# A change to a kernel

A Trainium2 kernel in Tile. Each change is traced through the code before it is run; then its result is given, and at the end why.

## The inputs

From the reference program:

~~~python
D_MODEL = 1024
BATCH = 1
SEQ = 512
DEPTH = 1
DEC_BATCH = 8
DEC_SEQ = 8
PAST_LEN = 4096
PAGE_SIZE = 128
HEAD_DIM = 64
D_RWKV = D_MODEL // 2
N_RWKV_HEADS = D_RWKV // HEAD_DIM
D_CONV = D_MODEL // 4
CONV_WIDTH = 31
D_XATTN = D_MODEL // 4
N_XATTN_HEADS = 4
XATTN_HEAD_DIM = D_XATTN // N_XATTN_HEADS
N_MEM = 256
LORA_DECAY = 64
LORA_A = 64
LORA_G = 160
D_SHIFT = 3 * D_RWKV + LORA_DECAY + LORA_A + LORA_G
N_BRANCH = 3
D_IN = D_SHIFT + 2 * D_CONV + D_XATTN + N_BRANCH * D_MODEL
D_FF = 2816
RMS_EPS = 1e-6
LN_EPS = 1e-5
GN_EPS = 64e-5
kernel_name = 'hybrid_rwkv7_conformer_conv_memxattn_macaron_step'
_first_inputs = setup_inputs
_narrow_inputs = setup_inputs
~~~

The reference program's inputs, by name, type and shape:

~~~text
x_prompt: float32 [1, 512, 1024]
mem_prompt: float32 [1, 256, 1024]
x_sample: float32 [8, 8, 1024]
state_wkv: float32 [1, 8, 8, 64, 64]
state_shift: float32 [1, 8, 1824]
state_conv: float32 [1, 8, 30, 256]
cache_mem_k: float32 [1, 8, 256, 4, 64]
cache_mem_v: float32 [1, 8, 256, 4, 64]
ffn1_norm: float32 [1, 1024]
ffn1_w_up: float32 [1, 1024, 5632]
ffn1_w_down: float32 [1, 2816, 1024]
mix_norm: float32 [1, 1024]
w_in: float32 [1, 1024, 5664]
mu_shift: float32 [1, 1824]
w0: float32 [1, 512]
w_decay_up: float32 [1, 64, 512]
a0: float32 [1, 512]
w_a_up: float32 [1, 64, 512]
w_g_up: float32 [1, 160, 512]
k_k: float32 [1, 512]
k_a: float32 [1, 512]
r_k: float32 [1, 8, 64]
gn_g: float32 [1, 512]
gn_b: float32 [1, 512]
w_rwkv_out: float32 [1, 512, 1024]
glu_b: float32 [1, 512]
conv_w: float32 [1, 31, 256]
conv_b: float32 [1, 256]
conv_ln_g: float32 [1, 256]
conv_ln_b: float32 [1, 256]
w_conv_out: float32 [1, 256, 1024]
w_mem_kv: float32 [1, 1024, 512]
w_xattn_out: float32 [1, 256, 1024]
w_o: float32 [1, 1024, 1024]
ffn2_norm: float32 [1, 1024]
ffn2_w_up: float32 [1, 1024, 5632]
ffn2_w_down: float32 [1, 2816, 1024]
final_norm: float32 [1024]
~~~

## The kernel

This version passes the check below. Parts that the changes do not touch are left out, as marked.

~~~python
from contextlib import ExitStack
import concourse.bass as bass
import concourse.tile as tile
from concourse import mybir
F32 = mybir.dt.float32
F32R = mybir.dt.float32r
AF = mybir.ActivationFunctionType
ALU = mybir.AluOpType
AX = mybir.AxisListType
PSUM = bass.MemoryType.PSUM
DRAM = bass.MemoryType.DRAM
D = 1024
SEQ = 512
NB = 8
TS = 8
N = SEQ + NB * TS
H = N // 2
FF = 2816
NF = FF // 128
FGROUPS = (8, 8, 6)
PLAN = ("A0 P0 I0 Y3 G0 J0 P1 B0 Y1 I1 X2 Y1 X2 J1 P2 B1 "
        "X1 I2 X2 C0 Y3 P3 J2 B2 X1 Z1 I3 Z3 J3 B3 Z4")
PADN = 8 * 65 + 8 * 9
GRP = 11
NPROB = 36
_COLS = {}
_NCOL = 0
# ... lines 28 to 32 left out
_CC = {"ident": 0, "ones": 128, "bd": 256, "cen": 384, "mp": 512, "ms": 640, "bm": 768, "eye": 776}
_NCC = 776 + GRP * 32
def _q8(t, q):
    return t.rearrange("p (b q) -> p b q", q=q)
class _Builder:
    def __init__(self, tc, a, dbg=None):
        self.tc, self.a, self.nc = tc, a, tc.nc
        self.V, self.A, self.T, self.G = tc.nc.vector, tc.nc.scalar, tc.nc.tensor, tc.nc.gpsimd
        self.dma = tc.nc.sync.dma_start
        self.store = tc.nc.sync.dma_start
        self.made = {}
        self.dbg = dbg or (lambda name, t: None)
    def par(self, name, i=0, rows=128):
        c = _COLS[name] + i
        return self.pv[:rows, c:c + 1]
    def con(self, name, w=128):
        return self.cst[:, _CC[name]:_CC[name] + w]
    def wload(self, src, n, pool=None, tag="", cap=512):
        w = self.wp.tile([128, 1024], F32, name="w")[:, :n]
        self.dma(w if len(src.shape) == 2 else w.rearrange("p (j c) -> p j c", j=src.shape[1]), src)
        parts = []
        for c in range(0, n, cap):
            x = w[:, c:min(c + cap, n)]
            hl = [(pool or self.wq).tile([128, cap], F32R, name="w" + t + tag)[:, :x.shape[1]] for t in "hl"]
            self.split(hl[0], hl[1], x)
            parts.append(hl)
        return lambda i, a, b: parts[a // cap][i][:, a % cap:(b - 1) % cap + 1]
    def split(self, hi, lo, x):
        self.A.copy(hi, x)
        self.V.tensor_tensor(lo, x, hi.bitcast(F32), ALU.subtract)
    def bank(self, tag="p"):
        return self.ps[tag].tile([128, 512], F32, name=tag, tag=tag)
    def mm3(self, p, w, x, n, h, m=128):
        c = slice(h * H, (h + 1) * H)
        for k in range(n):
            self.mm3k(p, w(0, k * m, (k + 1) * m), w(1, k * m, (k + 1) * m), x[k], c, k, n)
    def mm3k(self, p, wh, wl, x, c, k, n):
        for i, (l, r) in enumerate(((wh, 0), (wh, 1), (wl, 0))):
            self.T.matmul(p, l, x[r][:, c], start=k == 0 and i == 0, stop=k == n - 1 and i == 2)
    def proj(self, src, x, n=8, m=128):
        w = self.wload(src, n * m)
        ps = []
        for h in range(2):
            p = self.bank()[:m, :H]
            self.mm3(p, w, x, n, h, m)
            ps.append((slice(h * H, (h + 1) * H), p))
        return ps
    def full(self, tag, *ops):
        for h in range(2):
            c = slice(h * H, (h + 1) * H)
            p = self.bank(tag)[:, :H]
            for i, (l, r) in enumerate(ops):
                self.T.matmul(p, l, r[:, c], start=i == 0, stop=i == len(ops) - 1)
            yield c, p
    def sums(self, tag, ops, sel, c):
        w = sel.shape[1]
        b = self.blocks(c)
        p = self.bank(tag)[:, :len(b) * w]
        for i, (o, _) in enumerate(b):
            for q, t in enumerate(ops):
                self.T.matmul(p[:, i * w:(i + 1) * w], t[:, o:o + 128], sel, start=q == 0, stop=q == len(ops) - 1)
        return p
    def spread(self, tag, r, c=slice(0, N)):
        b = self.blocks(c)
        for i0 in range(0, len(b), 4):
            d = slice(b[i0][0] + b[i0][1], b[i0:i0 + 4][-1][0] + 128)
            p = self.bank(tag)[:, :d.stop - d.start]
            for i, (o, f) in enumerate(b[i0:i0 + 4], i0):
                self.T.matmul(p[:, o + f - d.start:o + 128 - d.start], r[f:, i], self.con("ident")[f:, f:],
                              start=True, stop=True)
            yield d, p
    def heads(self, t, r):
        t = t.rearrange("p (b c) -> p b c", c=64)
        self.A.copy(t, r.unsqueeze(2).broadcast_to([128, 10, 64]))
        return t.rearrange("p (b h) c -> p b (h c)", h=2)
    @staticmethod
    def blocks(c):
        n = (c.stop - c.start) // 128
        b = [(c.start + 128 * i, 0) for i in range(n)]
        if (c.stop - c.start) % 128:
            b.append((c.stop - 128, c.start + 128 * (n + 1) - c.stop))
        return b
    def build(self):
        tc, a = self.tc, self.a
        with ExitStack() as st:
            E = st.enter_context
            cp = E(tc.tile_pool(name="cp", bufs=1))
            self.wp = E(tc.tile_pool(name="wp", bufs=2))
            self.wq = E(tc.tile_pool(name="wq", bufs=3))
            self.xp = E(tc.tile_pool(name="xp", bufs=1))
            dr = E(tc.tile_pool(name="dr", bufs=1, space=DRAM))
            self.dr2 = E(tc.tile_pool(name="dr2", bufs=2, space=DRAM))
            self.pv = cp.tile([128, _NCOL], F32, name="pv")
            self.cst = cp.tile([128, _NCC], F32, name="cst")
            self.eps = cp.tile([128, 2], F32, name="eps")
            self.omu = cp.tile([128, 15], F32, name="omu")
            self.oka = cp.tile([128, 4], F32, name="oka")
            self.d_x1 = [dr.tile([128, N], F32, name=f"d_x1{i}") for i in range(8)]
            self.d_mb = [dr.tile([128, N], F32, name=f"d_mb{i}") for i in range(8)]
            self.d_g0 = [dr.tile([128, N], F32, name=f"d_g0{i}") for i in range(8)]
            self.d_ya = [dr.tile([128, N], F32, name=f"d_ya{i}") for i in range(4)]
            s_mem = ExitStack()
            mp = s_mem.enter_context(tc.tile_pool(name="mem", bufs=1))
            with ExitStack() as sf:
                F = sf.enter_context
                self.psum(F, p=8)
                x1p = F(tc.tile_pool(name="x1", bufs=1))
                fp = F(tc.tile_pool(name="f1", bufs=2))
                hp = F(tc.tile_pool(name="h1", bufs=1))
                x = [x1p.tile([128, N], F32, name=f"x{k}") for k in range(8)]
                self.dma(self.pv, a["pv"])
                raw = mp.tile([128, 8, 256], F32, name="memf").rearrange("p a b -> p (a b)")
                raw = [raw[:, 384 * k:384 * (k + 1)] for k in range(5)]
                for n in (2, 1):
                    w = self.wp.tile([128, 1024], F32, name="w")
                    raw += [w[:, 384 * k:384 * (k + 1)] for k in range(n)]
                for k in range(8):
                    self.dma(x[k], a["x"][:, k, :])
                    self.dma(raw[k].rearrange("p (j c) -> p j c", j=3),
                             a["wu1"][:3, :, 128 * k:128 * (k + 1)].rearrange("j p c -> p j c"))
                self.dma(self.cst, a["cst"])
                self.G.memset(self.eps[:, 0:1], 64e-5)
                self.G.memset(self.eps[:, 1:2], 1e-5)
                self.A.activation(self.eps[:, 0:1], self.eps[:, 0:1], AF.Copy)
                c = _COLS["mu"]
                self.V.tensor_scalar(self.omu, self.pv[:, c:c + 15], -1.0, 1.0, ALU.mult, ALU.add)
                c = _COLS["ka"]
                self.V.tensor_scalar(self.oka, self.pv[:, c:c + 4], -1.0, 1.0, ALU.mult, ALU.add)
                self.ffn(x, hp, fp, "g1", a["wu1"], a["wd1"], self.mix_norm, raw, lambda: self.mem_load(mp),
                         (self.mem_k, self.mem_v))
            s_ps = E(ExitStack())
            self.psum(s_ps.enter_context, p=3, g=2, c=3)
            sr = E(ExitStack())
            R = lambda name, bufs=1, st=sr: st.enter_context(tc.tile_pool(name=name, bufs=bufs, side="right"))
            s_cv, s_at = ExitStack(), ExitStack()
            op, gp, cc = R("op"), R("gp", 2), R("cc")
            cv = R("cv", 1, s_cv)
            kv = R("kv", 1, s_at)
            self.mem_keep(kv)
            s_mem.close()
            sl = E(ExitStack())
            B = lambda name, bufs=1: sl.enter_context(tc.tile_pool(name=name, bufs=bufs))
            self.lora(B("lp"))
            self.b1, self.b2 = B("b1"), {0: B("b20")}
            fill = {"X": [(lambda i=i: self.gated(gp, 2, "oc", self.oc, i, 2)) for i in range(8)],
                    "Y": [(lambda i=i: self.store(self.d_g0[i], self.gate(gp, 0, i))) for i in range(8)],
                    "Z": [(lambda i=i: self.gated(gp, 1, "cb", self.cb, i, 0)) for i in range(8)]}
            for step in PLAN.split():
                n = int(step[1:])
# ... lines 182 to 198 left out
                else:
                    self.conv(cv, us)
                    s_cv.close()
                    bp = sr.enter_context(tc.tile_pool(name="bp", bufs=1, side="right"))
# ... lines 203 to 205 left out
            sr.close()
            s_ps.close()
            self.psum(E, p=8)
            x2p = E(tc.tile_pool(name="x2", bufs=1, side="right"))
            x = [x2p.tile([128, N], F32, name=f"x2{k}") for k in range(8)]
            fp = E(tc.tile_pool(name="f2", bufs=2, side="right"))
            with tc.tile_pool(name="mg", bufs=1) as mg, tc.tile_pool(name="mt", bufs=4) as mt:
                self.merge(x, mg, mt)
            with tc.tile_pool(name="h2", bufs=1) as hp:
                self.ffn(x, hp, fp, "g2", a["wu2"], a["wd2"], self.final)
    @staticmethod
    def padded(t):
        return _q8(t[:, :520], 65), _q8(t[:, 520:592], 9)
    def psum(self, E, **bufs):
        self.ps = {t: E(self.tc.tile_pool(name="ps" + t, bufs=n, space=PSUM)) for t, n in bufs.items()}
    def xg(self):
        return [[self.xp.tile([128, N], F32R, name=f"x{i}{k}") for i in "hl"] for k in range(8)]
    def rstd(self, fp, ss, h):
        q = self.sums("p", [ss], self.con("ones", 1), slice(h * H, (h + 1) * H))
        t = fp.tile([128, 3], F32, name="rt", bufs=2)
        self.V.tensor_scalar(t, q, 1.0 / D, 1e-6, ALU.mult, ALU.add)
        self.A.activation(t, t, AF.Sqrt)
        self.V.reciprocal(t, t)
        return t
    def rows(self, fp, t, h):
        r = fp.tile([128, H], F32, name="r" + str(h), bufs=1)
        for _, p in self.spread("p", t.unsqueeze(2).broadcast_to([128, 3, 128]), slice(h * H, (h + 1) * H)):
            self.A.copy(r, p)
        return r
    def sumsq(self, fp, ss, x, k, s):
        if k == 0:
            self.A.activation(ss[:, s], x[:, s], AF.Square)
        else:
            sq = fp.tile([128, N], F32, name="t1")
            self.A.activation(sq[:, s], x[:, s], AF.Square)
            self.V.tensor_tensor(ss[:, s], ss[:, s], sq[:, s], ALU.add)
    def ffn(self, x, hp, fp, g, wu, wd, done, raw=None, mid=None, kv=()):
        V, A = self.V, self.A
        xg = self.xg()
        for k in range(8):
            gk = self.par(g, k)
            A.activation(xg[k][0], x[k], AF.Copy, scale=gk)
            V.scalar_tensor_tensor(xg[k][1], x[k], gk, xg[k][0].bitcast(F32), ALU.mult, ALU.subtract)
            if raw:
                if k == 0:
                    pre = [[(slice(h * H, (h + 1) * H), self.bank()[:, :H]) for h in range(2)] for _ in range(3)]
                hl = [hp.tile([128, 768], F32R, name=f"w{t}d{k}")[:, :384] for t in "hl"]
                self.split(hl[0], hl[1], raw[k])
                for j, ps in enumerate(pre):
                    for c, p in ps:
                        self.mm3k(p, hl[0][:, 128 * j:128 * j + 128], hl[1][:, 128 * j:128 * j + 128], xg[k], c, k, 8)
        if not raw:
            pre = [self.proj(wu[i], xg) for i in range(3)]
        ss = fp.tile([128, N], F32, name="ss", bufs=1)
        for k in range(8):
            self.sumsq(fp, ss, x[k], k, slice(0, N))
        r = [self.rstd(fp, ss, h) for h in range(2)]
        r = [self.rows(fp, t, h) for h, t in enumerate(r)]
        up = lambda i: pre[i] if i < 3 else self.proj(wu[i], xg)
        f0 = 0
        for n in FGROUPS:
            last = f0 + n == NF
            h = []
            for j in range(n):
                p = up(2 * (f0 + j))
                t1 = fp.tile([128, N], F32, name="t1")
                for (c, q), ri in zip(p, r):
                    V.tensor_tensor(t1[:, c], q, ri, ALU.mult)
                A.activation(t1, t1, AF.Silu)
                p = up(2 * (f0 + j) + 1)
                t2 = fp.tile([128, N], F32, name="t2")
                hj = [hp.tile([128, N], F32R, name=f"h{i}{j}") for i in "hl"]
                for (c, q), ri in zip(p, r):
                    V.tensor_tensor(t2[:, c], q, ri, ALU.mult)
                    if j == n - 1:
                        V.tensor_tensor(t2[:, c], t2[:, c], t1[:, c], ALU.mult)
                        self.split(hj[0][:, c], hj[1][:, c], t2[:, c])
                if j < n - 1:
                    V.tensor_tensor(t2, t2, t1, ALU.mult)
                    self.split(hj[0], hj[1], t2)
                h.append(hj)
            if not last:
                for m in range(8):
                    for c, p in self.proj(wd[m, :, f0 * 128:(f0 + n) * 128], h, n):
                        V.scalar_tensor_tensor(x[m][:, c], p, 0.5, x[m][:, c], ALU.mult, ALU.add)
            if f0 == 0 and mid:
                mid()
            f0 += n
        w = [self.wload(wd[m, :, (NF - n) * 128:], n * 128, hp, f"d{m}", n * 128) for m in range(8)]
        ss = fp.tile([128, N], F32, name="ss", bufs=1)
        for i in range(2):
            s = slice(i * H, (i + 1) * H)
            for m in range(8):
                p = self.bank()[:, :H]
                self.mm3(p, w[m], h, n, i)
                V.scalar_tensor_tensor(x[m][:, s], p, 0.5, x[m][:, s], ALU.mult, ALU.add)
                self.sumsq(fp, ss, x[m], m, s)
                if i == 1 and m == 1:
                    r = self.rstd(fp, ss, 0)
                if i == 1 and m == 3:
                    done(x, fp, slice(0, H), self.rows(fp, r, 0))
        if kv:
            kv[0]()
        r = self.rstd(fp, ss, 1)
        if kv:
            kv[1]()
        done(x, fp, s, self.rows(fp, r, 1))
    def mem_load(self, mp):
        mem = mp.tile([128, 8, 256], F32, name="memf")
        self.m = [mp.tile([128, 8, 256], F32R, name="mem" + i) for i in "hl"]
        for j in range(2):
            s = slice(4 * j, 4 * j + 4)
            self.dma(mem[:, s, :], self.a["mem"][:, s, :])
            self.split(self.m[0][:, s, :], self.m[1][:, s, :], mem[:, s, :])
        self.kv0 = mp.tile([128, 8, 256], F32, name="memf")[:, :4, :]
    def mem_k(self):
        m = self.m
        for c in range(2):
            w = self.wload(self.a["wk"][c], 1024)
            p = self.bank()[:, :256]
            for k in range(8):
                self.mm3k(p, w(0, k * 128, (k + 1) * 128), w(1, k * 128, (k + 1) * 128), [t[:, k, :] for t in m],
                          slice(0, 256), k, 8)
            self.A.copy(self.kv0[:, c, :], p)
        self.dma(self.a["memk"], self.kv0[:, :2, :])
    def mem_v(self):
        m = self.m
        ps = [self.bank()[:, :256], self.bank()[:, :256]]
        for j in range(2):
            w = self.wload(self.a["wv"][j], 1024)
            for c, p in enumerate(ps):
                for k in range(4):
                    l = [t[:, 4 * j + k, c * 128:(c + 1) * 128] for t in m]
                    r = [w(i, k * 256, (k + 1) * 256) for i in range(2)]
                    self.mm3k(p, l[0], l[1], r, slice(0, 256), 4 * j + k, 8)
        for c, p in enumerate(ps):
            self.A.copy(self.kv0[:, 2 + c, :], p)
        self.dma(self.a["memv"], self.kv0[:, 2:, :])
    def mem_keep(self, kv):
        self.kT = kv.tile([128, 2, 2, 256], F32, name="kT")
        self.vm = kv.tile([128, 2, 256], F32, name="vm")
        self.G.memset(self.kT, 0.0)
        for h in range(2):
            o = slice(64 * h, 64 * h + 64)
            self.A.copy(self.kT[o, :, h, :], self.kv0[o, :2, :])
        self.A.copy(self.vm, self.kv0[:, 2:, :])
    def mix_norm(self, x, fp, s, r):
        if s.start == 0:
            self.xn = self.xg()
        for k in range(8):
            self.dma(self.d_x1[k][:, s], x[k][:, s])
            t = fp.tile([128, N], F32, name="t2")[:, :H]
            self.V.scalar_tensor_tensor(t, x[k][:, s], self.par("gm", k), r, ALU.mult, ALU.mult)
            self.split(self.xn[k][0][:, s], self.xn[k][1][:, s], t)
    def shifted(self, m, out, zp):
        V, A = self.V, self.A
        rows = 32 if m == 14 else 128
        p = self.proj(self.a["w14"] if m == 14 else self.a["win"][m], self.xn, 8, rows)
        self.z.reverse()
        z = self.z[0][:rows]
# ... lines 366 to 371 left out
        t = zp.tile([128, SEQ + 9 * NB], F32, name="zt")[:rows]
        A.activation(t, z[:, :SEQ + 9 * NB], AF.Copy, scale=self.par("mu", m, rows))
        om = self.omu[:rows, m:m + 1]
        V.scalar_tensor_tensor(out[:, :SEQ], z[:, 1:1 + SEQ], om, t[:, :SEQ], ALU.mult, ALU.add)
        V.scalar_tensor_tensor(_q8(out[:, SEQ:], 8), zs[:, :, 1:9], om, _q8(t[:, SEQ:], 9)[:, :, 1:9], ALU.mult, ALU.add)
    def lora(self, lp):
        A, a = self.A, self.a
        self.ssh = lp.tile([128, 15, NB], F32, name="ssh")
        self.sho = lp.tile([128, 15, 9], F32, name="sho")
        self.wda = lp.tile([128, 512], F32, name="wda")
        self.wg = [lp.tile([128, 512], F32, name="wg0"), lp.tile([128, 512], F32, name="wg1")[:32]]
        self.G.memset(self.sho[:, 14, :], 0.0)
        self.dma(self.ssh, a["ssh"])
        self.dma(self.wda, a["wda"])
        self.dma(self.wg[0], a["wg0"])
        self.dma(self.wg[1], a["wg1"])
        self.la = lp.tile([128, N], F32, name="la")
        aux = lp.tile([128, 600], F32, name="aux")
        self.lg = [lp.tile([128, N], F32, name="lg0"), aux[:32, :N]]
        self.t11 = aux[64:96, :N].rearrange("p (h c t) -> p h c t", h=2, c=9)
        self.zz = aux[96:128, :16 * 33].rearrange("p (h c t) -> p h c t", h=2, c=8)
        self.z = [lp.tile([128, SEQ + 81], F32, name=f"z{i}") for i in range(2)]
        self.gi = lp.tile([128, PADN], F32, name="gi")
        self.st = [lp.tile([128, 128], F32, name=f"st{i}") for i in range(3)]
        self.ms = lp.tile([128, NB, 128], F32, name="ms")
        self.ax = lp.tile([128, 9, 64], F32, name="ax")
        for t in self.z:
            self.G.memset(t[:, 0:1], 0.0)
        self.G.memset(self.gi, 0.0)
        for t in self.padded(self.gi):
            self.G.memset(t[:, :, 0:1], 1.0)
        for t in self.st + [self.ms, self.ax]:
            self.G.memset(t, 0.0)
        with self.tc.tile_pool(name="lz", bufs=1, side="right") as zp:
            self.shifted(12, self.la, zp)
            A.activation(self.la[:64], self.la[:64], AF.Tanh)
            for i in range(2):
                self.shifted(13 + i, self.lg[i], zp)
                A.activation(self.lg[i], self.lg[i], AF.Sigmoid)
    def glu(self, ap, cc):
        V, A, a = self.V, self.A, self.a
        us = []
        self.cs = [cc.tile([128, N], F32, name=f"cc{j}") for j in range(2)]
        for j in range(2):
            up = ap.tile([128, 30 + SEQ], F32, name=f"up{j}")
            ue = ap.tile([128, NB, 38], F32, name=f"ue{j}")
            self.G.memset(up[:, :30], 0.0)
            self.dma(ue[:, :, :30], a["scv"][:, j])
            p = self.proj(a["win"][16 + j], self.xn)
            sg = ap.tile([128, N], F32, name="sg", bufs=2)
            for c, q in p:
                A.activation(sg[:, c], q, AF.Sigmoid, bias=self.par("glb", 2 + j))
            (_, p0), (_, p1) = self.proj(a["win"][14 + j], self.xn)
            b = self.par("glb", j)
            V.scalar_tensor_tensor(up[:, 30:30 + H], p0, b, sg[:, :H], ALU.add, ALU.mult)
            V.scalar_tensor_tensor(up[:, 30 + H:], p1[:, :SEQ - H], b, sg[:, H:SEQ], ALU.add, ALU.mult)
            V.scalar_tensor_tensor(ue[:, :, 30:], _q8(p1[:, SEQ - H:], 8), b, _q8(sg[:, SEQ:], 8), ALU.add,
                                   ALU.mult)
            self.dma(a["cvo"][:, j, 0, :], up[:, SEQ:])
            self.dma(a["cvo"][:, j, 1:, :], ue[:, :, 8:])
            us.append((up, ue))
        return us
    def conv(self, ap, us):
        V, A, a = self.V, self.A, self.a
        cs = self.cs
        for c, j, (up, ue) in zip(cs, range(2), us):
            cv = _q8(c[:, SEQ:], 8)
            for k in range(31):
                w = self.par("cw", 31 * j + k)
                if k == 0:
                    V.tensor_scalar(c[:, :SEQ], up[:, :SEQ], w, self.par("cb", j), ALU.mult, ALU.add)
                    V.tensor_scalar(cv, ue[:, :, :8], w, self.par("cb", j), ALU.mult, ALU.add)
                else:
                    V.scalar_tensor_tensor(c[:, :SEQ], up[:, k:k + SEQ], w, c[:, :SEQ], ALU.mult, ALU.add)
                    V.scalar_tensor_tensor(cv, ue[:, :, k:k + 8], w, cv, ALU.mult, ALU.add)
        mean = ap.tile([128, N], F32, name="sg", bufs=2)
        for c, p in self.full("g", *[(self.con("ones"), t) for t in cs]):
            A.activation(mean[:, c], p, AF.Copy, scale=1.0 / 256)
        sq = []
        for j in range(2):
            V.tensor_tensor(cs[j], cs[j], mean, ALU.subtract)
            sq.append(ap.tile([128, N], F32, name="sg", bufs=2))
            A.activation(sq[j], cs[j], AF.Square)
        p = self.sums("g", sq, self.con("ones", 1), slice(0, N))
        r = ap.tile([128, 5], F32, name="rt")
        A.activation(r, p, AF.Sqrt, scale=1.0 / 256, bias=self.eps[:, 1:2])
# ... lines 458 to 461 left out
        for j in range(2):
            A.activation(cs[j], cs[j], AF.Silu, scale=self.par("lng", j), bias=self.par("lnb", j))
            self.dbg(f"cs{j}", cs[j])
    def conv_out(self, bp):
        self.cb = [[bp.tile([128, N], F32R, name=f"cb{j}{i}") for i in "hl"] for j in range(2)]
        for (hi, lo), c in zip(self.cb, self.cs):
            self.split(hi, lo, c)
    def softmax(self, ap, p, s):
        V, A = self.V, self.A
        n = p.shape[1]
        mx = ap.tile([128, 2], F32, name="mx", bufs=2)[:, :n]
        sm = ap.tile([128, 2], F32, name="sm", bufs=2)[:, :n]
        V.tensor_reduce(mx, p, op=ALU.max, axis=AX.X)
        V.tensor_scalar(mx, mx, -0.125, None, ALU.mult)
        for i in range(n):
            A.activation(s[:, i, :], p[:, i, :], AF.Exp, bias=mx[:, i:i + 1], scale=0.125, accum_out=sm[:, i:i + 1])
        V.reciprocal(sm, sm)
        return sm
    def attention(self, ap, op):
        V, A, T, a = self.V, self.A, self.T, self.a
        ident = self.con("ident")
        q = []
        for j in range(2):
            q.append(ap.tile([128, N], F32, name=f"q{j}"))
            for c, p in self.proj(a["win"][18 + j], self.xn):
                A.copy(q[j][:, c], p)
        self.oc = [[op.tile([128, N], F32R, name=f"oc{j}{i}") for i in "hl"] for j in range(2)]
        for j in range(2):
            for t in range(4):
                ps = self.bank("c").rearrange("p (h m) -> p h m", h=2)
                T.matmul(ps, q[j][:, t * 128:(t + 1) * 128], self.kT[:, j], start=True, stop=True)
                s = ap.tile([128, 2, 256], F32, name="s", bufs=2)
                sm = self.softmax(ap, ps, s)
                ps = self.bank("c")
                for h in range(2):
                    for m in range(2):
                        T.transpose(ps[:, (2 * h + m) * 128:(2 * h + m + 1) * 128], s[:, h, m * 128:(m + 1) * 128],
                                    ident)
                pt = ap.tile([128, 2, 2, 128], F32, name="pt", bufs=2)
                A.copy(pt, ps.rearrange("p (h m t) -> p h m t", h=2, m=2))
                ps = self.bank("c")[:, :256]
                ot = ap.tile([128, 128], F32, name="ot", bufs=2)
                for h in range(2):
# ... lines 505 to 512 left out
                A.copy(hi, ps)
                V.tensor_tensor(lo, ps, hi.bitcast(F32), ALU.subtract)
        qs = ap.tile([128, 2, NB, 32], F32, name="qs")
        self.G.memset(qs, 0.0)
        for j in range(2):
            for h in range(2):
                o = slice(64 * h, 64 * h + 64)
                n = 2 * j + h
                A.copy(qs[o, j, :, 8 * n:8 * n + 8], _q8(q[j][o, SEQ:], 8))
        po = self.bank("c").rearrange("p (j b c) -> p j b c", j=2, b=NB, c=32)
        for g in range(2):
            ps = self.bank("c")[:, :256]
            for b in range(4):
                kc = ap.tile([128, 2, 256], F32, name="kc", bufs=3)
# ... lines 527 to 529 left out
            s = ap.tile([128, 2, 256], F32, name="s", bufs=2)
            sm = self.softmax(ap, ps.unsqueeze(1), s[:, :1])
            V.tensor_scalar(s[:, 0], s[:, 0], sm, None, ALU.mult)
            ps = self.bank("c")
            for m in range(2):
                T.transpose(ps[:, m * 128:(m + 1) * 128], s[:, 0, m * 128:(m + 1) * 128], ident)
            pts = ap.tile([128, 256], F32, name="pts")
            A.copy(pts, ps[:, :256])
            for b in range(4):
                vc = ap.tile([128, 2, 256], F32, name="vc", bufs=3)
# ... lines 540 to 545 left out
        for j in range(2):
            for h in range(2):
                o = slice(64 * h, 64 * h + 64)
                hi, lo = (_q8(self.oc[j][i][o, SEQ:], 8) for i in range(2))
                A.copy(hi, po[o, j, :, 8 * h:8 * h + 8])
                V.tensor_tensor(lo, po[o, j, :, 8 * h:8 * h + 8], hi.bitcast(F32), ALU.subtract)
        for j in range(2):
            self.dbg(f"oc{j}", self.oc[j][0].bitcast(F32))
    def gate(self, pool, n, i):
        g = pool.tile([128, N], F32, name="gate", bufs=2)
        for c, p in self.proj(self.a["win"][20 + 8 * n + i], self.xn):
            self.A.activation(g[:, c], p, AF.Sigmoid)
        return g
    def gated(self, pool, n, wname, y, i, first):
        g = self.gate(pool, n, i)
        for c, p in self.proj(self.a["w" + wname][i], y, 2):
            self.V.tensor_tensor(g[:, c], p, g[:, c], ALU.mult)
        if not first:
            m = pool.tile([128, N], F32, name="gm", bufs=1)
            self.dma(m, self.d_mb[i])
            self.V.tensor_tensor(g, g, m, ALU.add)
        self.store(self.d_mb[i], g)
    def prep(self, j):
        V, A, T, a = self.V, self.A, self.T, self.a
        b1, b2 = self.b1, self.b2[j % 2]
        con, par = self.con, self.par
        ident, bd = con("ident"), con("bd")
        tmp = lambda name, bufs=1: b1.tile([128, N], F32, name=name, bufs=bufs)
        def parts(t, o=0):
            return _q8(t[:, :SEQ], 64), _q8(t[:, SEQ:N], 8)
        k, r, v = tmp("k"), tmp("r"), b2.tile([128, N], F32, name="v")
        sg = b1.tile([128, 640], F32, name="u1", bufs=2)[:, :N]
        for c, p in self.full("g", (self.wda[:64, 128 * j:128 * j + 128], self.la[:64])):
            A.activation(sg[:, c], p, AF.Sigmoid, bias=par("w0", j))
        w = b1.tile([128, PADN], F32, name="w")
        g = b1.tile([128, PADN], F32, name="g")
# ... lines 582 to 587 left out
        gc = b2.tile([128, 16], F32, name="gc")
# ... lines 589 to 593 left out
        ra = b2.tile([128, 9, 2, 64], F32, name="ra")
        kb = b2.tile([128, 9, 2, 64], F32, name="kb")
# ... lines 596 to 599 left out
        before = self.padded(g)[0][:, :, 0:64], self.padded(g)[1][:, :, 0:8]
        after = self.padded(g)[0][:, :, 1:65], self.padded(g)[1][:, :, 1:9]
        rafter = self.padded(rg)[0][:, :, 1:65], self.padded(rg)[1][:, :, 1:9]
        self.shifted(4 + j, k, b1)
        sq = b1.tile([128, 640], F32, name="u1", bufs=2)[:, :N]
        A.activation(sq, k, AF.Square, scale=par("kk", j))
        p = self.sums("g", [sq], bd[:, ::64], slice(0, N))
        rt = b1.tile([128, 10], F32, name="rt")
# ... lines 608 to 610 left out
        nr = b1.tile([128, 640], F32, name="u1", bufs=2)[:, :N]
        for c, p in self.spread("g", self.heads(b1.tile([128, 640], F32, name="u1", bufs=2), rt)):
# ... lines 613 to 618 left out
        A.activation(av, av, AF.Identity, scale=par("ka", j), bias=self.oka[:, j:j + 1])
# ... lines 620 to 632 left out
        gr = b2.tile([128, 2, 9, 128], F32, name="gr")
# ... lines 634 to 644 left out
    def chain(self, j):
        V, A, T = self.V, self.A, self.T
        con, par = self.con, self.par
# ... lines 648 to 650 left out
        kbt = b3.tile([128, 9, 128], F32, name="kbt")
        vu = b3.tile([128, 9, 128], F32, name="vu")
# ... lines 653 to 664 left out
        sq, rs = (b3.tile([128, 640], F32, name="u2", bufs=2)[:, :N] for _ in range(2))
# ... lines 666 to 672 left out
        rt = b3.tile([128, 10], F32, name="rt")
        A.activation(rt, p, AF.Sqrt, scale=1.0 / 64, bias=self.eps[:, 0:1])
        V.reciprocal(rt, rt)
        for c, p in self.spread("c", self.heads(b3.tile([128, 640], F32, name="u2", bufs=2), rt)):
            V.tensor_tensor(rs[:, c], rs[:, c], p, ALU.mult)
        A.activation(rs, rs, AF.Identity, scale=par("gng", j), bias=par("gnb", j))
# ... lines 679 to 684 left out
    def inverse(self, j):
        V, A = self.V, self.A
        b1, gr = self.b1, self.made[j][0]
        s1 = self.dr2.tile([NPROB, 1024], F32, name="s1")
        s2 = self.dr2.tile([NPROB, 33 * 32], F32, name="s2")
        s3 = self.dr2.tile([18, 32, 33], F32, name="s3")
        np_ = 3 * NPROB
        lt = b1.tile([128, 1024], F32, name="lt")[:np_]
        tt = b1.tile([128, GRP, 32], F32, name="tt")[:np_]
        t2 = b1.tile([128, 368], F32, name="pr")[:np_, :32 * GRP].rearrange("p (t j) -> p t j", j=GRP)
# ... lines 695 to 701 left out
        sub = b1.tile([128, 11], F32, name="sub")[:np_]
# ... lines 703 to 706 left out
        for t in [*range(1, 22, 2), *range(23, 32)]:
            m = 2 if t < 22 else 1
            n, e = (t + m - 1) // 3 + 1, t + m
            pr = b1.tile([128, 368], F32, name="pr")[:np_, :n * m * e].rearrange("p (n m e) -> p n m e", n=n, m=m)
# ... lines 711 to 725 left out
        A, T, gr = self.A, self.T, self.made[j][0]
        t1, zz = self.t11, self.zz
# ... lines 728 to 740 left out
    def solve(self, c, gr, vu, inter):
        T = self.T
# ... lines 743 to 748 left out
        xs = self.b3.tile([128, 128], F32, name="xs")
# ... lines 750 to 755 left out
    def chunks(self, j, gr, kbt, vu, ra, gc):
        V, A, T = self.V, self.A, self.T
        m = None
        for c in range(8):
# ... lines 760 to 763 left out
            if c:
                mg = self.b3.tile([128, 128], F32, name="mg", bufs=2)
# ... lines 766 to 783 left out
    def sample_chunk(self, j, gr, kbt, vu, ra, gc):
        V, A, T = self.V, self.A, self.T
# ... lines 786 to 800 left out
        for h in range(2):
            s = slice(64 * h, 64 * h + 64)
            vx = b3.tile([128, 640], F32, name="u2", bufs=2)[:, :NB * 64].rearrange("p (b v) -> p b v", v=64)
# ... lines 804 to 811 left out
    def merge(self, x, mg, mt):
        V, A, a = self.V, self.A, self.a
        ya = []
        for j in range(4):
            t = mt.tile([128, N], F32, name="yl")
            self.dma(t, self.d_ya[j])
            ya.append([mg.tile([128, N], F32R, name=f"ya{i}{j}") for i in "hl"])
            self.split(ya[j][0], ya[j][1], t)
        mh = []
        for i in range(8):
            g = mt.tile([128, N], F32, name="gate")
            self.dma(g, self.d_g0[i])
            mb = mt.tile([128, N], F32, name="mb")
            self.dma(mb, self.d_mb[i])
            mh.append([mg.tile([128, N], F32R, name=f"m{q}{i}") for q in "hl"])
            if i % 2 == 0:
                w = self.wload(a["wya"][i:i + 2].rearrange("j p c -> p j c"), 1024)
            for h in range(2):
                c = slice(h * H, (h + 1) * H)
                p = self.bank()[:, :H]
                o = i % 2 * 512
                self.mm3(p, lambda q, f, t: w(q, o + f, o + t), ya, 4, h)
                V.tensor_tensor(g[:, c], p, g[:, c], ALU.mult)
                V.tensor_tensor(g[:, c], mb[:, c], g[:, c], ALU.add)
                if i == 7:
                    self.split(mh[i][0][:, c], mh[i][1][:, c], g[:, c])
            if i < 7:
                self.split(mh[i][0], mh[i][1], g)
        for m in range(8):
            x1 = mt.tile([128, N], F32, name="x1")
            self.dma(x1, self.d_x1[m])
            for c, p in self.proj(a["wo"][m], mh):
                V.tensor_tensor(x[m][:, c], p, x1[:, c], ALU.add)
            self.dbg(f"x2_{m}", x[m])
    def final(self, x, fp, s, r):
        for k in range(8):
            self.V.scalar_tensor_tensor(x[k][:, s], x[k][:, s], self.par("gf", k), r, ALU.mult, ALU.mult)
            (self.nc.scalar.dma_start if s.start and k % 2 else self.dma)(self.a["y"][:, k, s], x[k][:, s])
def _prep(inp):
# ... lines 851 to 856 left out
    def chan(t):
        n, c = t.shape
        return np.ascontiguousarray(t.T.reshape(c // 128, 128, n).transpose(1, 0, 2))
    def wt(w, cols=128):
        K, M = w.shape
        return np.ascontiguousarray(
            w.reshape(K // 128, 128, M // cols, cols).transpose(2, 1, 0, 3).reshape(M // cols, 128, K // 128 * cols))
    def vec(v):
        n = v.shape[0]
        if n % 128:
            v = np.concatenate([v, np.zeros(128 - n % 128, v.dtype)])
        return v.reshape(-1, 128).T
# ... lines 869 to 903 left out
    same = (i[:, None] // 64 == i[None, :] // 64).astype(np.float32)
# ... lines 905 to 920 left out
_OUTS = {
# ... lines 922 to 924 left out
def _unpack(o):
    import numpy as np
    y = o["y"].transpose(2, 1, 0).reshape(N, D)
    sh = o["sho"].transpose(2, 1, 0).reshape(9, 15 * 128)[:, :1824]
    cv = o["cvo"].transpose(2, 3, 1, 0).reshape(9, 30, 256)
    ws = o["wso"].reshape(1, 1, 8, 64, 64).transpose(0, 1, 2, 4, 3)
    wss = o["wss"].reshape(8, 64, NB, 64).transpose(2, 0, 3, 1)[None]
    mk = o["memk"].transpose(2, 1, 0).reshape(1, 1, 256, 4, 64)
    mv = o["memv"].transpose(1, 0, 2).reshape(1, 1, 256, 4, 64)
    out = (y[None, :SEQ], y[SEQ:].reshape(NB, TS, D), ws, sh[None, 0:1], cv[None, 0:1], mk, mv, wss, sh[None, 1:],
           cv[None, 1:])
    return tuple(np.ascontiguousarray(t) for t in out)
def kernel(**inputs):
# ... lines 938 to 943 left out
    for n, v in arrays.items():
        a[n] = nc.dram_tensor(n, v.shape, mybir.dt.from_np(v.dtype), kind="ExternalInput").ap()
    for n, s in _OUTS.items():
        a[n] = nc.dram_tensor(n, s, F32, kind="ExternalOutput").ap()
# ... lines 948 to 952 left out
~~~

## The check

Each version is built for the chip and then run in the instruction-level simulator with its race detector on. The run must end, and the outputs must be finite and agree with the reference within bounds. A version can fail by a data race, a semaphore race, a deadlock, NaN or inf, wrong values, a read of memory that it has not written, or a refusal by the build. The simulator fills memory that was never written with NaN and refuses most reads of bytes that still belong to an earlier tile. Tile gives a tile its slot at its first write; tiles of one tag take their slots in the order in which the code first writes them, while other ready work may be reordered; a deadlock over slots is found when the kernel is built.

## Change 1, to the kernel above

~~~diff
--- before.py
+++ after.py
@@ -17,7 +17,8 @@
 H = N // 2
 FF = 2816
 NF = FF // 128
-FGROUPS = (8, 8, 6)
+FGROUPS = (4, 4, 4, 4, 4, 2)
+PLAIN = 3
 PLAN = ("A0 P0 I0 Y3 G0 J0 P1 B0 Y1 I1 X2 Y1 X2 J1 P2 B1 "
         "X1 I2 X2 C0 Y3 P3 J2 B2 X1 Z1 I3 Z3 J3 B3 Z4")
 PADN = 8 * 65 + 8 * 9
@@ -117,8 +118,6 @@
         with ExitStack() as st:
             E = st.enter_context
             cp = E(tc.tile_pool(name="cp", bufs=1))
-            self.wp = E(tc.tile_pool(name="wp", bufs=2))
-            self.wq = E(tc.tile_pool(name="wq", bufs=3))
             self.xp = E(tc.tile_pool(name="xp", bufs=1))
             dr = E(tc.tile_pool(name="dr", bufs=1, space=DRAM))
             self.dr2 = E(tc.tile_pool(name="dr2", bufs=2, space=DRAM))
@@ -136,20 +135,22 @@
             with ExitStack() as sf:
                 F = sf.enter_context
                 self.psum(F, p=8)
+                self.wp, self.wq = (F(tc.tile_pool(name=t, bufs=b)) for t, b in (("wp", 3), ("wq", 6)))
                 x1p = F(tc.tile_pool(name="x1", bufs=1))
                 fp = F(tc.tile_pool(name="f1", bufs=2))
                 hp = F(tc.tile_pool(name="h1", bufs=1))
+                self.strassen_pools(F)
                 x = [x1p.tile([128, N], F32, name=f"x{k}") for k in range(8)]
                 self.dma(self.pv, a["pv"])
-                raw = mp.tile([128, 8, 256], F32, name="memf").rearrange("p a b -> p (a b)")
-                raw = [raw[:, 384 * k:384 * (k + 1)] for k in range(5)]
-                for n in (2, 1):
+                raw = []
+                for n in (2, 2, 2):
                     w = self.wp.tile([128, 1024], F32, name="w")
-                    raw += [w[:, 384 * k:384 * (k + 1)] for k in range(n)]
+                    raw += [w[:, 512 * k:512 * (k + 1)] for k in range(n)]
+                raw += [self.sp.tile([128, 512], F32, name="p") for _ in range(2)]
                 for k in range(8):
                     self.dma(x[k], a["x"][:, k, :])
-                    self.dma(raw[k].rearrange("p (j c) -> p j c", j=3),
-                             a["wu1"][:3, :, 128 * k:128 * (k + 1)].rearrange("j p c -> p j c"))
+                    self.dma(raw[k].rearrange("p (j c) -> p j c", j=4),
+                             a["wu1"][:4, :, 128 * k:128 * (k + 1)].rearrange("j p c -> p j c"))
                 self.dma(self.cst, a["cst"])
                 self.G.memset(self.eps[:, 0:1], 64e-5)
                 self.G.memset(self.eps[:, 1:2], 1e-5)
@@ -170,6 +171,7 @@
             kv = R("kv", 1, s_at)
             self.mem_keep(kv)
             s_mem.close()
+            self.wp, self.wq = (s_ps.enter_context(tc.tile_pool(name=t, bufs=b)) for t, b in (("wp", 2), ("wq", 3)))
             sl = E(ExitStack())
             B = lambda name, bufs=1: sl.enter_context(tc.tile_pool(name=name, bufs=bufs))
             self.lora(B("lp"))
@@ -206,20 +208,25 @@
             sr.close()
             s_ps.close()
             self.psum(E, p=8)
+            self.wp, self.wq = (E(tc.tile_pool(name=t, bufs=b)) for t, b in (("wp", 3), ("wq", 6)))
             x2p = E(tc.tile_pool(name="x2", bufs=1, side="right"))
             x = [x2p.tile([128, N], F32, name=f"x2{k}") for k in range(8)]
             fp = E(tc.tile_pool(name="f2", bufs=2, side="right"))
             with tc.tile_pool(name="mg", bufs=1) as mg, tc.tile_pool(name="mt", bufs=4) as mt:
                 self.merge(x, mg, mt)
-            with tc.tile_pool(name="h2", bufs=1) as hp:
+            with tc.tile_pool(name="h2", bufs=1) as hp, ExitStack() as sf:
+                self.strassen_pools(sf.enter_context)
                 self.ffn(x, hp, fp, "g2", a["wu2"], a["wd2"], self.final)
     @staticmethod
     def padded(t):
         return _q8(t[:, :520], 65), _q8(t[:, 520:592], 9)
     def psum(self, E, **bufs):
         self.ps = {t: E(self.tc.tile_pool(name="ps" + t, bufs=n, space=PSUM)) for t, n in bufs.items()}
+    def strassen_pools(self, F):
+        self.xe = F(self.tc.tile_pool(name="xe", bufs=1))
+        self.sp = F(self.tc.tile_pool(name="sp", bufs=3))
     def xg(self):
-        return [[self.xp.tile([128, N], F32R, name=f"x{i}{k}") for i in "hl"] for k in range(8)]
+        return [[self.xp.tile([128, N], F32R, name=f"x{2 * k + i}") for i in range(2)] for k in range(8)]
     def rstd(self, fp, ss, h):
         q = self.sums("p", [ss], self.con("ones", 1), slice(h * H, (h + 1) * H))
         t = fp.tile([128, 3], F32, name="rt", bufs=2)
@@ -239,58 +246,125 @@
             sq = fp.tile([128, N], F32, name="t1")
             self.A.activation(sq[:, s], x[:, s], AF.Square)
             self.V.tensor_tensor(ss[:, s], ss[:, s], sq[:, s], ALU.add)
+    def operands(self, x, fp, g, r):
+        V, G, A = self.V, self.G, self.A
+        out = []
+        for p in range(4):
+            t = []
+            for k in (2 * p, 2 * p + 1):
+                t.append(fp.tile([128, N], F32, name=f"t{k % 2 + 1}"))
+                for h, ri in enumerate(r):
+                    c = slice(h * H, (h + 1) * H)
+                    V.scalar_tensor_tensor(t[-1][:, c], x[k][:, c], self.par(g, k), ri, ALU.mult, ALU.mult)
+            b11, b12, b21, b22 = (u[:, h * H:(h + 1) * H] for u in t for h in range(2))
+            t1, t2, t3, t4 = (fp.tile([128, H], F32, name=n) for n in ("m1", "m1", "s6", "s6"))
+            G.tensor_tensor(t1, b11, b12, ALU.subtract)
+            G.tensor_tensor(t2, b22, t1, ALU.add)
+            G.tensor_tensor(t3, b12, b22, ALU.subtract)
+            G.tensor_tensor(t4, b21, t2, ALU.subtract)
+            ops = {}
+            for i, (n, src) in enumerate((("b11", b11), ("b21", b21), ("b22", b22), ("t1", t1), ("t2", t2),
+                                          ("t3", t3), ("t4", t4))):
+                q = 7 * p + i
+                o = (self.xp if q < 16 else self.xe).tile([128, 2, H], F32R, name=f"x{q}")
+                self.split(o[:, 0], o[:, 1], src)
+                ops[n] = o
+            out.append(ops)
+        return out
+    def strassen(self, fp, wu, i, xs):
+        V, G, A = self.V, self.G, self.A
+        w = []
+        for m in range(2):
+            w.append(self.wp.tile([128, 1024], F32, name="w"))
+            self.dma(w[m], wu[i + m])
+        a11, a12, a21, a22 = (t.rearrange("p (k e c) -> p k e c", e=2, c=128)[:, :, e, :] for t in w for e in range(2))
+        def total(u, v):
+            s = self.sp.tile([128, 512], F32, name="p")
+            s = s.rearrange("p (k c) -> p k c", c=128)
+            G.tensor_tensor(s, u, v, ALU.add)
+            return s
+        def product(p, src, b, first):
+            hl = [self.wq.tile([128, 512], F32R, name="w" + t) for t in "hl"]
+            v = [t.rearrange("p (k c) -> p k c", c=128) for t in hl]
+            self.split(v[0], v[1], src)
+            for k in range(4):
+                c = slice(128 * k, 128 * k + 128)
+                for q, (l, o) in enumerate(((0, 0), (0, 1), (1, 0))):
+                    self.T.matmul(p, hl[l][:, c], xs[k][b][:, o], start=first and k == 0 and q == 0,
+                                  stop=k == 3 and q == 2, skip_group_check=True)
+        pa, pb, pc = (self.bank()[:, :H] for _ in range(3))
+        m1, s6, s67 = (fp.tile([128, H], F32, name=n) for n in ("m1", "s6", "s67"))
+        t1, t2 = (fp.tile([128, N], F32, name=n) for n in ("t1", "t2"))
+        product(pa, a11, "b11", True)
+        A.copy(m1, pa)
+        p1 = total(a21, a22)
+        p2 = total(p1, a11)
+        product(pb, p2, "t2", True)
+        V.tensor_tensor(s6, pb, m1, ALU.subtract)
+        product(pa, a12, "b21", False)
+        A.activation(t1[:, :H], pa, AF.Silu)
+        product(pb, total(a11, a21), "t3", False)
+        V.tensor_tensor(s67, pb, m1, ALU.subtract)
+        product(pc, p1, "t1", True)
+        V.tensor_tensor(t2[:, H:], s67, pc, ALU.subtract)
+        product(pb, a22, "t4", False)
+        V.tensor_tensor(t2[:, :H], pb, m1, ALU.subtract)
+        product(pc, total(p2, a12), "b22", False)
+        V.tensor_tensor(t1[:, H:], pc, s6, ALU.subtract)
+        A.activation(t1[:, H:], t1[:, H:], AF.Silu)
+        return t1, t2
     def ffn(self, x, hp, fp, g, wu, wd, done, raw=None, mid=None, kv=()):
         V, A = self.V, self.A
-        xg = self.xg()
+        room = lambda s, j: [hp.tile([128, N], F32R, name=f"h{s}{i}{j}") for i in "hl"]
+        xg = [room(k // 4, k % 4) for k in range(8)]
         for k in range(8):
             gk = self.par(g, k)
             A.activation(xg[k][0], x[k], AF.Copy, scale=gk)
             V.scalar_tensor_tensor(xg[k][1], x[k], gk, xg[k][0].bitcast(F32), ALU.mult, ALU.subtract)
             if raw:
                 if k == 0:
-                    pre = [[(slice(h * H, (h + 1) * H), self.bank()[:, :H]) for h in range(2)] for _ in range(3)]
-                hl = [hp.tile([128, 768], F32R, name=f"w{t}d{k}")[:, :384] for t in "hl"]
+                    pre = [[(slice(h * H, (h + 1) * H), self.bank()[:, :H]) for h in range(2)] for _ in range(4)]
+                hl = [self.wq.tile([128, 512], F32R, name="w" + t) for t in "hl"]
                 self.split(hl[0], hl[1], raw[k])
                 for j, ps in enumerate(pre):
                     for c, p in ps:
                         self.mm3k(p, hl[0][:, 128 * j:128 * j + 128], hl[1][:, 128 * j:128 * j + 128], xg[k], c, k, 8)
         if not raw:
-            pre = [self.proj(wu[i], xg) for i in range(3)]
+            pre = [self.proj(wu[i], xg) for i in range(4)]
         ss = fp.tile([128, N], F32, name="ss", bufs=1)
         for k in range(8):
             self.sumsq(fp, ss, x[k], k, slice(0, N))
         r = [self.rstd(fp, ss, h) for h in range(2)]
         r = [self.rows(fp, t, h) for h, t in enumerate(r)]
-        up = lambda i: pre[i] if i < 3 else self.proj(wu[i], xg)
-        f0 = 0
-        for n in FGROUPS:
-            last = f0 + n == NF
+        up = lambda i: pre[i] if i < 4 else self.proj(wu[i], xg)
+        def plain(f):
+            t1, t2 = (fp.tile([128, N], F32, name=n) for n in ("t1", "t2"))
+            for i, t in enumerate((t1, t2)):
+                for (c, q), ri in zip(up(2 * f + i), r):
+                    V.tensor_tensor(t[:, c], q, ri, ALU.mult)
+                if i == 0:
+                    A.activation(t1, t1, AF.Silu)
+            return t1, t2
+        def down(m, h, f0):
+            for c, p in self.proj(wd[m, :, f0 * 128:(f0 + len(h)) * 128], h, len(h)):
+                V.scalar_tensor_tensor(x[m][:, c], p, 0.5, x[m][:, c], ALU.mult, ALU.add)
+        first = [plain(f) for f in range(PLAIN)]
+        xs = self.operands(x, fp, g, r)
+        f0, behind = 0, []
+        for n_, n in enumerate(FGROUPS):
             h = []
             for j in range(n):
-                p = up(2 * (f0 + j))
-                t1 = fp.tile([128, N], F32, name="t1")
-                for (c, q), ri in zip(p, r):
-                    V.tensor_tensor(t1[:, c], q, ri, ALU.mult)
-                A.activation(t1, t1, AF.Silu)
-                p = up(2 * (f0 + j) + 1)
-                t2 = fp.tile([128, N], F32, name="t2")
-                hj = [hp.tile([128, N], F32R, name=f"h{i}{j}") for i in "hl"]
-                for (c, q), ri in zip(p, r):
-                    V.tensor_tensor(t2[:, c], q, ri, ALU.mult)
-                    if j == n - 1:
-                        V.tensor_tensor(t2[:, c], t2[:, c], t1[:, c], ALU.mult)
-                        self.split(hj[0][:, c], hj[1][:, c], t2[:, c])
-                if j < n - 1:
-                    V.tensor_tensor(t2, t2, t1, ALU.mult)
-                    self.split(hj[0], hj[1], t2)
+                t1, t2 = first[f0 + j] if f0 + j < PLAIN else self.strassen(fp, wu, 2 * (f0 + j), xs)
+                hj = room(n_ % 2, j)
+                V.tensor_tensor(t2, t2, t1, ALU.mult)
+                self.split(hj[0], hj[1], t2)
                 h.append(hj)
-            if not last:
-                for m in range(8):
-                    for c, p in self.proj(wd[m, :, f0 * 128:(f0 + n) * 128], h, n):
-                        V.scalar_tensor_tensor(x[m][:, c], p, 0.5, x[m][:, c], ALU.mult, ALU.add)
-            if f0 == 0 and mid:
-                mid()
+                for m in behind[8 * j // n:8 * (j + 1) // n]:
+                    m()
+            behind = [(lambda m=m, h=h, f0=f0: down(m, h, f0)) for m in range(8)]
             f0 += n
+        if mid:
+            mid()
         w = [self.wload(wd[m, :, (NF - n) * 128:], n * 128, hp, f"d{m}", n * 128) for m in range(8)]
         ss = fp.tile([128, N], F32, name="ss", bufs=1)
         for i in range(2):
@@ -311,20 +385,21 @@
             kv[1]()
         done(x, fp, s, self.rows(fp, r, 1))
     def mem_load(self, mp):
-        mem = mp.tile([128, 8, 256], F32, name="memf")
-        self.m = [mp.tile([128, 8, 256], F32R, name="mem" + i) for i in "hl"]
+        self.m = [self.xe.tile([128, 2, 256], F32R, name=f"x{16 + k}") for k in range(8)]
         for j in range(2):
-            s = slice(4 * j, 4 * j + 4)
-            self.dma(mem[:, s, :], self.a["mem"][:, s, :])
-            self.split(self.m[0][:, s, :], self.m[1][:, s, :], mem[:, s, :])
-        self.kv0 = mp.tile([128, 8, 256], F32, name="memf")[:, :4, :]
+            w = self.wp.tile([128, 1024], F32, name="w").rearrange("p (k t) -> p k t", k=4)
+            self.dma(w, self.a["mem"][:, 4 * j:4 * j + 4, :])
+            for k in range(4):
+                t = self.m[4 * j + k]
+                self.split(t[:, 0], t[:, 1], w[:, k])
+        self.kv0 = mp.tile([128, 4, 256], F32, name="kv0")
     def mem_k(self):
         m = self.m
         for c in range(2):
             w = self.wload(self.a["wk"][c], 1024)
             p = self.bank()[:, :256]
             for k in range(8):
-                self.mm3k(p, w(0, k * 128, (k + 1) * 128), w(1, k * 128, (k + 1) * 128), [t[:, k, :] for t in m],
+                self.mm3k(p, w(0, k * 128, (k + 1) * 128), w(1, k * 128, (k + 1) * 128), [m[k][:, 0], m[k][:, 1]],
                           slice(0, 256), k, 8)
             self.A.copy(self.kv0[:, c, :], p)
         self.dma(self.a["memk"], self.kv0[:, :2, :])
@@ -335,7 +410,7 @@
             w = self.wload(self.a["wv"][j], 1024)
             for c, p in enumerate(ps):
                 for k in range(4):
-                    l = [t[:, 4 * j + k, c * 128:(c + 1) * 128] for t in m]
+                    l = [m[4 * j + k][:, i, c * 128:(c + 1) * 128] for i in range(2)]
                     r = [w(i, k * 256, (k + 1) * 256) for i in range(2)]
                     self.mm3k(p, l[0], l[1], r, slice(0, 256), 4 * j + k, 8)
         for c, p in enumerate(ps):
~~~

### Trace

1. The diff, hunk by hunk.
 - `FGROUPS` becomes six groups summing to 22, and `PLAIN = 3` is new.
 - `wp` and `wq` move from the outer stack into phases. Their bufs are 3 and 6 in both ffn phases, and 2 and 3 in the middle.
 - `raw` becomes eight [128, 512] pieces, six from three `w` tiles and two from `sp` tag `p`. The DMA takes `wu1[:4]`.
 - `strassen_pools` adds `xe` (bufs 1) and `sp` (bufs 3). `xg()` renames its tags to x0..x15.
 - `operands` and `strassen` are new.
 - `ffn` places `xg` in the h tags, raises `pre` from 3 to 4 projections, keeps three `plain` results and delays the down projections.
 - `mem_load`, `mem_k` and `mem_v` use x16..x23 and `kv0`.

2. Raw loads. The three `w` tiles use the three slots of `wp`, and the two `p` tiles use two of the three slots of `sp`. Piece k is 4*128 = 512 columns, which matches `"p (j c) -> p j c", j=4`. The split writes full 512-column `wh` and `wl` tiles, and the last slice is 384:512. Shapes agree.

3. Space in the first phase, in bytes per partition.
 - xp: 16*2304 = 36864. kv0: 4096. wp: 12288. wq: 2*6*2048 = 24576. x1: 18432.
 - f1: t1 and t2 take 9216, m1, s6 and s67 take 6912, ss 2304, r0 and r1 2304, rt 64, so 20800.
 - h1: 16*2304 = 36864 for h, plus 16*1024 = 16384 for the last down weights.
 - xe: 12*2304 = 27648. sp: 6144.
 - These sum to 204096. The constants add 4512 for `cst`, about 128 for the three small tiles, and `pv`, whose `_NCOL` is in left-out lines.
 - That is 208736 plus `pv`, against about 212992 usable. The visible part leaves about 4,100 bytes, or about 1,000 columns for `pv`. The named parameters need far fewer, so no overflow shows, although the exact total cannot be formed.

4. Is the Strassen algebra right? Here t1 = b11-b12, t2 = b22+t1, t3 = b12-b22 and t4 = b21-t2.
 - C11: pa = a11·b11 + a12·b21.
 - s67 = (a11+a21+a22)·t2 + (a11+a21)·t3 - a11·b11 = a21·b11 + a22·(b11-b12+b22).
 - Less pc = (a21+a22)·(b11-b12), this gives a21·b12 + a22·b22, which is C22.
 - Adding a22·t4 to pb gives a21·b11 + a22·b21, which is C21.
 - pc plus (p2+a12)·b22, less s6, gives a11·b12 + a12·b22, which is C12.
 All four blocks come out.

5. Do block indices match? `"p (k e c)"` puts contraction block 2k+e into a·(e+1), and `operands` uses rows 2p and 2p+1. `b11, b12, b21, b22` run over u and then h. Pair 0, pair 2 and pair 3 all line up.

6. PSUM accumulation in `product`: `start` is true only on the first matmul of each of pa, pb and pc, each a tile of its own bank. Later products carry `start=False` and add on the set bits. The Trainium skill's PSUM page allows a synchronised read in mid-group, and Tile orders those reads. No engine instruction takes two PSUM inputs, and GpSimd sees only SBUF.

7. `pre` and the PSUM slots. `self.psum(F, p=8)` gives tag `p` eight slots, and `bank` makes a [128, 512] F32 tile, one 2 KiB bank each. There are 8 banks in all. At k = 0 the code runs `pre = [[... self.bank()[:, :H]) for h in range(2)] for _ in range(4)]`, which is 4*2 = 8 tiles. The `mm3k` calls of k = 0 first write all eight. Middle trip k = 4 and last trip k = 7 accumulate into the same tiles. After the loop every slot is held.

8. Who needs a ninth bank before one is released? Next comes `r = [self.rstd(fp, ss, h) for h in range(2)]`. `rstd` calls `self.sums("p", ...)`, which executes `p = self.bank(tag)`. Its matmul is the first write of the ninth tile of tag `p`, so it needs a released slot. `rows` then takes further tiles through `spread("p", ...)`.

9. What releases a `pre` tile? Its only readers are in `plain`: `V.tensor_tensor(t[:, c], q, ri, ALU.mult)`. Here `ri` is the tile from `self.rows`, computed from the result of `rstd`. So the release of `pre[0]` waits for the rows, the rows wait for `rstd`, and `rstd` waits for a bank that only a `pre` release can supply. That closes a cycle.

10. Can reordering avoid it? Could the `sums` tile take a slot before the eighth `pre` tile? First writes of one tag follow code order, and all eight `pre` tiles are first written at k = 0, before `rstd` in the code. No other tile of tag `p` is live earlier in this phase to be freed. The old code held 3*2 = 6 banks and left two, enough for `rstd` and `rows`. The new count leaves zero.

11. The second `ffn` call has the same shape: `pre = [self.proj(wu[i], xg) for i in range(4)]` also holds eight banks before `rstd`. It would meet the same cycle.

12. Remaining places, briefly. `first` keeps three t1/t2 pairs on tags with two slots. Pair 2's t1 can follow the multiply of pair 0. Its t2 needs the split of pair 0 into `room(0, 0)`, which waits for `xg[0]`, last read by the matmuls of up(5). Those matmuls need banks only, so that chain does not itself close. `mem_load` writes x16..x23 after the last Strassen product in code, and the splits fill both halves before `mem_k` reads them.

13. Weighing: the algebra, indices and visible space hold. The bank cycle of steps 7 to 10 is certain on every schedule and is found while slots are assigned at build, before any value is computed. The forecast is a deadlock over the PSUM slots of tag `p`.

Verdict before the run: it deadlocks (chance of passing: 3 in 100).

### Result

The version deadlocked.

~~~text
DeadlockException: Deadlock detected!
Tile p_892 (needed by I-893, InstTensorTensor from kernel.py::284) is waiting for a slot of tag 'p' (without tag= or offset=, a tile's tag is its name) of pool 'sp' (bufs=3); all of that tag's slots are held by p_801, p_803, p_839.
Tile w_919 (needed by I-920, InstDMACopy from kernel.py::279) is waiting for a slot of tag 'w' (without tag= or offset=, a tile's tag is its name) of pool 'wp' (bufs=3); all of that tag's slots are held by w_772, w_774, w_917.
Tile p_448 (needed by I-449, InstMatmult from kernel.py::94) is waiting for a slot of tag 'p' (without tag= or offset=, a tile's tag is its name) of pool 'psp' (bufs=8); all of that tag's slots are held by p_179, p_180, p_181, p_182, p_183, p_184, p_185, p_186.
Tile wh_822 (needed by I-824, InstTensorCopy from kernel.py::62) is waiting for a slot of tag 'wh' (without tag= or offset=, a tile's tag is its name) of pool 'wq' (bufs=6); all of that tag's slots are held by wh_494, wh_498, wh_557, wh_561, wh_784, wh_805.
If the tiles on a line above must be live at the same time, raise bufs= for their tag or give some of them another tag.
  line 1023, in kernel: with tile.TileContext(nc) as tc:
~~~

## Trying a fix

Steps 7 to 11 found this fault. `p_448` waits for pool `psp`, whose eight slots hold `p_179` to `p_186`, the eight `pre` banks. Three projections instead of four free two banks for `rstd` and `rows`, in both branches; `up` must follow.

~~~diff
--- before.py
+++ after.py
@@ -324,5 +324,5 @@
             if raw:
                 if k == 0:
-                    pre = [[(slice(h * H, (h + 1) * H), self.bank()[:, :H]) for h in range(2)] for _ in range(4)]
+                    pre = [[(slice(h * H, (h + 1) * H), self.bank()[:, :H]) for h in range(2)] for _ in range(3)]
                 hl = [self.wq.tile([128, 512], F32R, name="w" + t) for t in "hl"]
                 self.split(hl[0], hl[1], raw[k])
@@ -331,5 +331,5 @@
                         self.mm3k(p, hl[0][:, 128 * j:128 * j + 128], hl[1][:, 128 * j:128 * j + 128], xg[k], c, k, 8)
         if not raw:
-            pre = [self.proj(wu[i], xg) for i in range(4)]
+            pre = [self.proj(wu[i], xg) for i in range(3)]
         ss = fp.tile([128, N], F32, name="ss", bufs=1)
         for k in range(8):
@@ -337,5 +337,5 @@
         r = [self.rstd(fp, ss, h) for h in range(2)]
         r = [self.rows(fp, t, h) for h, t in enumerate(r)]
-        up = lambda i: pre[i] if i < 4 else self.proj(wu[i], xg)
+        up = lambda i: pre[i] if i < 3 else self.proj(wu[i], xg)
         def plain(f):
             t1, t2 = (fp.tile([128, N], F32, name=n) for n in ("t1", "t2"))
~~~

Six banks stay held, so two serve `rstd` and `rows`; `up(3)` is then projected normally, and the fourth raw block is loaded but unused. The waits on `sp`, `wp` and `wq` should vanish, since their holders wait for products behind the blocked matmul. The risks are the three plain pairs on two slots, which step 12 leaves open but which seem to drain after `up(5)`, and the tight space total with `pv` unknown. Chance of passing: 82 in 100.

The patched version passed the check.

The pass confirms that six held banks leave enough for `rstd` and `rows`, and that no second slot cycle was hidden; it was not run on a chip. The patch cures the fault but gives up the fourth early projection. `j=4` still loads and splits a block that no matmul reads, which could be cut to 384 columns. The forecast says that step 12 "leaves open" the plain pairs; step 12 judged that chain not to close.

## Why change 1 failed

The rule that decides the case is that a tag has `bufs` slots, first written in code order, so a tile whose release depends on a later tile of the same tag must leave a slot free for it. The first half comes from the message and the stated check; the second follows from it. Before the change, `range(3)` kept two of the eight banks free for the row statistics.

On a chip. The build stops while the instructions are being ordered, so no program exists and nothing reaches a chip.

The trace in hindsight. The forecast was right, and steps 7 to 10 decided it.

Step 12 is false where it says "Those matmuls need banks only". `up(5)` goes through `proj` and `wload`, which also take a `w` slot of `wp` and `wh` and `wl` slots of `wq`. The patched version keeps those pools and that order and passes, so no cycle closes there.

Step 3 rests on the left-out `_NCOL`; its printed sums recount to 204096 and 208736. The patched version has the same pools and passes, which settles the space doubt. The second `ffn` call of step 11 was not run as a separate case; the patch changes it too.

To carry over. When a change raises the number of accumulators held across a later computation, count the held tiles against the tag's `bufs`. Then check whether the operand that their only readers need itself takes a slot of that tag.
